# A change to a kernel

A Trainium2 kernel in raw Bass. Each change is traced through the code before it is run; then its result is given, and at the end why.

## The inputs

From the reference program:

~~~python
D_MODEL = 1024
BATCH = 1
SEQ = 256
DEPTH = 2
DEC_BATCH = 8
DEC_SEQ = 1
PAST_LEN = 1024
PAGE_SIZE = 128
N_EVEN = (DEPTH + 1) // 2
N_ODD = DEPTH // 2
MIX_WIDTH = D_MODEL
CONV_CH = MIX_WIDTH // 2
CONV_GROUPS = 8
CONV_W = 3
SGU_CH = MIX_WIDTH // 2
SGU_GROUPS = 4
SGU_GROUP_CH = SGU_CH // SGU_GROUPS
CHUNK = 128
N_HEADS = 16
HEAD_DIM = MIX_WIDTH // N_HEADS
N_KV_HEADS = 4
GROUP = N_HEADS // N_KV_HEADS
ROPE_DIM = HEAD_DIM // 4
ROPE_THETA = 500000.0
IDX_HEADS = 8
IDX_DIM = 64
IDX_ROPE_DIM = IDX_DIM // 4
TOPK_MAX = 256
Q_BLOCK = 64
D_FF = 256 * ((8 * D_MODEL // 3 + 255) // 256)
N_EXPERTS = 8
TOP_K = 2
D_EXPERT = D_MODEL
ALPHA = (2 * DEPTH) ** 0.25
BETA = (8 * DEPTH) ** -0.25
LN_EPS = 1e-5
EVEN_IN = 3 * CONV_CH + 2 * SGU_CH
EVEN_SPLITS = [CONV_CH, 2 * CONV_CH, 3 * CONV_CH, 3 * CONV_CH + SGU_CH]
Q_END = N_HEADS * HEAD_DIM
K_END = Q_END + N_KV_HEADS * HEAD_DIM
V_END = K_END + N_KV_HEADS * HEAD_DIM
QI_END = V_END + IDX_HEADS * IDX_DIM
~~~

The reference program's inputs, by name, type and shape:

~~~text
x_prompt: float32 [1, 256, 1024]
x_sample: float32 [8, 1, 1024]
cache_k: float32 [1, 80, 128, 4, 64]
cache_v: float32 [1, 80, 128, 4, 64]
cache_kidx: float32 [1, 80, 128, 64]
state_conv: float32 [1, 8, 2, 512]
page_table: int32 [8, 8]
ln1_g: float32 [2, 1024]
ln1_b: float32 [2, 1024]
ln2_g: float32 [2, 1024]
ln2_b: float32 [2, 1024]
w_in_even: float32 [1, 1024, 2560]
conv_w: float32 [1, 3, 512]
sgu_ln_g: float32 [1, 512]
sgu_ln_b: float32 [1, 512]
sgu_w: float32 [1, 4, 128, 128]
sgu_b: float32 [1, 4, 128]
w_out_even: float32 [1, 1024, 1024]
ffn_w1: float32 [1, 1024, 2816]
ffn_w3: float32 [1, 1024, 2816]
ffn_w2: float32 [1, 2816, 1024]
w_in_odd: float32 [1, 1024, 2120]
w_out_odd: float32 [1, 1024, 1024]
router_w: float32 [1, 1024, 8]
router_b: float32 [1, 8]
moe_w1: float32 [1, 8, 1024, 1024]
moe_w3: float32 [1, 8, 1024, 1024]
moe_w2: float32 [1, 8, 1024, 1024]
~~~

## The kernel

This version passes the check below. Parts that the changes do not touch are left out, as marked.

~~~python
from contextlib import ExitStack
import numpy as np
import concourse.bass as bass
from concourse import mybir
F32 = mybir.dt.float32
I32 = mybir.dt.int32
U32 = mybir.dt.uint32
ALU = mybir.AluOpType
ACT = mybir.ActivationFunctionType
AX = mybir.AxisListType.X
P = 128
D = 1024
KD = D // P
TP, TS = 256, 8
T = TP + TS
CH = 512
FF = 2816
KF = FF // P
NE = 8
CAP = 104
ROUNDS = -(-(TP + TS) // CAP)
TILES = [[t for t in range(3) if min(P * t + P, TP + TS) > CAP * r] for r in range(ROUNDS)]
SELS = [sum(len(x) for x in TILES[:r]) for r in range(ROUNDS)]
PAST, PAGE = 1024, 128
NPOOL = 80
NPG = PAST // PAGE
RUN = 8
TOPK_P, TOPK_S = 64, 256
ALPHA = 4.0 ** 0.25
EPS = 1e-5
NEG = -1e30
TAKEN = -3e38
NSLOT = 6
NB = 4
V_LN1G, V_LN1B, V_LN2G, V_LN2B, V_SG, V_SB, V_CW, NVEC = 0, 16, 32, 48, 64, 68, 72, 84
QI, KI, KK, VV, QQ = 0, 4, 5, 7, 9
ROPED = [QI, QI + 1, QI + 2, QI + 3, KI, KK, KK + 1] + [QQ + c for c in range(KD)]
class Count:
    def __init__(self, sem):
        self.sem, self.base, self.k, self.phase = sem, 0, 0, 0
    def inc(self, ins, by=1):
        ins.then_inc(self.sem, by)
        self.k += by
        return self.base + self.k
    def enter(self, i, per):
        self.start, self.per = self.base + self.k, per
        self.base, self.k, self.phase = self.start + i * per, 0, self.start
    def leave(self, n):
        assert self.k == self.per, (self.k, self.per)
        self.base, self.k = 0, self.start + n * self.per
        self.phase = 0
def build(nc, x_prompt, x_sample, cache_k, cache_v, cache_kidx, state_conv, page_table,
# ... lines 53 to 57 left out
    with ctx:
        ctx.enter_context(nc.allow_non_contiguous_dma(reason="small tables and packed vectors"))
        def sb(name, shape, dt=F32):
            return ctx.enter_context(nc.sbuf_tensor(name, shape, dt))
        def sem(name):
            return ctx.enter_context(nc.semaphore(name))
# ... lines 64 to 66 left out
        xT, rT = xw[:, :, 0:T], rw[:, :, 0:T]
# ... lines 68 to 72 left out
        square = sb("square", [P, 5, P])
# ... lines 74 to 122 left out
        ident = square[:, 0, :]
        rot = square[:, 1, :]
        swap = square[:, 2, :]
        before = square[:, 3, :]
        all1 = square[:, 4, :]
        ps = [ctx.enter_context(nc.psum_tensor(f"ps{i}", [P, 512], F32)) for i in range(8)]
        xtok = scr[:, 0:2048].rearrange("p (t d) -> p t d", t=2)
        xstok = scr[0:8, 2048:3072]
# ... lines 131 to 145 left out
        S = [scr[:, 2048 + 1024 * i:3072 + 1024 * i].rearrange("p (u h s) -> p u h s", u=2, h=2) for i in range(2)]
        PT = [scr[:, 4096 + 1024 * i:5120 + 1024 * i] for i in range(2)]
# ... lines 148 to 150 left out
        X = cache[:, 0:1032]
# ... lines 152 to 155 left out
        SS = slot[1][:, 0:1032]
# ... lines 157 to 165 left out
        pickq = tail[:, 650:682]
        flat2 = lambda a: a[:].rearrange("p c t -> p (c t)")
        kraw = [[flat2(a)[:, 1024 * i:1024 * i + 1024] for a in (rw, sqT) for i in range(2)],
                [slot[2][:, 1024 * i:1024 * i + 1024] for i in range(4)]]
        KT = [slot[s][:, :].rearrange("p (b j x) -> p b j x", b=4, j=2) for s in (3, 0)]
        vraw = [flat2(rw)[:, 0:2048], slot[2][:, 0:2048], flat2(sqT)[:, 0:2048], slot[2][:, 2048:4096],
                slot[3][:, 0:2048], slot[0][:, 0:2048], slot[3][:, 2048:4096], slot[0][:, 2048:4096]]
        flat = lambda a: a[:].rearrange("p c t -> p (c t)")
        xrow = flat(hT)[:, 0:3072].rearrange("p (t d) -> p t d", t=3)
        hg = flat(hT)[:, 3072:3072 + KD * CAP].rearrange("p (c s) -> p c s", c=KD)
        xgT = flat(hT)[:, 4000:4000 + KD * CAP].rearrange("p (c s) -> p c s", c=KD)
        xg = flat(rw)[0:CAP, 0:D]
        orow = flat(yT)[0:CAP, 0:D]
        sel = scr[:, 0:3 * NE * CAP].rearrange("p (t e s) -> p t e s", t=3, e=NE)
        res = scr[:, :].rearrange("p (t k d) -> p t k d", t=3, k=2)
        silug = silu[:].rearrange("p a t -> p (a t)")[:, 0:2 * CAP].rearrange("p (a s) -> p a s", a=2)
        def slab(s, k, n):
            return slot[s][:, 0:k * n].rearrange("p (k n) -> p k n", k=k)
        consts_in, x_in, even_in, idx_in = sem("consts_in"), sem("x_in"), sem("even_in"), sem("idx_in")
        slab_in = [sem(f"slab_in{s}") for s in range(NSLOT)]
        pool_consts, causal_w = sem("pool_consts"), sem("causal_w")
        group_done = sem("group_done")
        group_free = sem("group_free")
        silu_done = sem("silu_done")
        even_t, even_tc = sem("even_t"), sem("even_tc")
        sq_done = sem("sq_done")
        strips_done, part_done, rg_done = sem("strips_done"), sem("part_done"), sem("rg_done")
        fold_done, hid_done, biased = sem("fold_done"), sem("hid_done"), sem("biased")
        strip_ready = sem("strip_ready")
        stats_done, var_done, std_done = sem("stats_done"), sem("var_done"), sem("std_done")
        centred, x_ready = sem("centred"), sem("x_ready")
        vt_done, vt_copied = sem("vt_done"), sem("vt_copied")
        z_done, z_t, z_copied = sem("z_done"), sem("z_t"), sem("z_copied")
        rot_done, roped, cosd = sem("rot_done"), sem("roped"), sem("cosd")
        tok_t, tok_copied = sem("tok_t"), sem("tok_copied")
        dots_done, rel_done, rel_used = sem("dots_done"), sem("rel_done"), sem("rel_used")
        sc_clear = sem("sc_clear")
# ... lines 203 to 214 left out
        spt_done, spt_copied, sv_done, om_done = sem("spt_done"), sem("spt_copied"), sem("sv_done"), sem("om_done")
        so_t, so_done = sem("so_t"), sem("so_done")
        route_in, route_done, gate_e = sem("route_in"), sem("route_done"), sem("gate_e")
        xt_t, xt_copied, rows_stored = sem("xt_t"), sem("xt_copied"), sem("rows_stored")
        gathers_due, tokg_done = sem("gathers_due"), sem("tokg_done")
        chosen, counted, passes_ready = sem("chosen"), sem("counted"), sem("passes_ready")
        sel_ready, sel_done, cur_ready = sem("sel_ready"), sem("sel_done"), sem("cur_ready")
        xg_in, rowk_ready, gb_in = sem("xg_in"), sem("rowk_ready"), sem("gb_in")
        res_in = [sem(f"res_in{t}") for t in range(3)]
        zeros_ready, rows_cleared = sem("zeros_ready"), sem("rows_cleared")
        fvar, fstd, final_ready = sem("fvar"), sem("fstd"), sem("final_ready")
        even_stored, state_stored, kv_stored, y_stored = (
            sem("even_stored"), sem("state_stored"), sem("kv_stored"), sem("y_stored"))
        dchain, tchain = sem("dchain"), sem("tchain")
        block = ctx.enter_context(nc.Block())
        S_EIN, S_EOUT, S_UP, S_UPLAST = (0, 1, 2, 3, 4), (5, 0), (1, 2, 3, 4, 5), 0
        S_DOWN, S_OIN, S_OOUT = (1, 2, 3, 4), (5, None, 1, 2, 3), (4, 5)
        EIN_ORDER = (4, 1, 2, 3, 0)
        G_EIN = KD
        G_MIX = G_EIN + 20
        G_EOUT = G_MIX + 4
        G_UP = G_EOUT + KD
        G_DOWN = G_UP + 2 * KF
        G_OIN = G_DOWN + KD
        G_OOUT = G_OIN + 18
        G_XG = G_OOUT + KD
        G_MOE = G_XG + 2
        G_EXP = KD + 2 + 2
        kdim = "(k p) n -> p k n"
        def up_views(s):
            v = slot[s][:, :].rearrange("p (w k n) -> p w k n", w=2, k=KD)
            return v[:, 0], v[:, 1]
        @block.sync
        def _(sp):
            last = [None] * NSLOT
            def slot_free(s, value):
                if last[s] is not None:
                    sp.wait_ge(group_done, last[s])
                last[s] = value
            def load(s, dst, src):
                sp.dma_start(dst, src).then_inc(slab_in[s], 16)
            sp.dma_start(xtok, x_prompt[0].rearrange("(t p) d -> p t d", p=P)).then_inc(x_in, 16)
            sp.dma_start(xstok, x_sample[:, 0, :]).then_inc(x_in, 16)
            sp.dma_start(square[:], c_square.rearrange("a p q -> p a q")).then_inc(consts_in, 16)
            w = w_in_even[0].rearrange(kdim, p=P)
            for n, (s, c) in enumerate(zip(S_EIN, EIN_ORDER)):
                slot_free(s, G_EIN + 4 * (n + 1))
                load(s, slab(s, KD, 512), w[:, :, 512 * c:512 * c + 512])
            w = w_out_even[0].rearrange(kdim, p=P)
            for c, s in enumerate(S_EOUT):
                slot_free(s, G_EOUT + 4 * (c + 1))
                load(s, slab(s, KD, 512), w[:, :, 512 * c:512 * c + 512])
            w1, w3 = (w[0].rearrange(kdim, p=P) for w in (ffn_w1, ffn_w3))
            before = [last[s] for s in S_UP]
            with sp.Fori(0, 2) as i:
                for n, s in enumerate(S_UP):
                    sp.wait_ge(group_done, before[n] + i * (G_UP + 4 * (n + 1) - before[n]))
                    a, b = up_views(s)
                    load(s, a, w1[:, :, bass.ds(i * 1280 + n * 256, 256)])
                    load(s, b, w3[:, :, bass.ds(i * 1280 + n * 256, 256)])
            for n, s in enumerate(S_UP):
                last[s] = G_UP + 20 + 4 * (n + 1)
            slot_free(S_UPLAST, G_DOWN)
            a, b = up_views(S_UPLAST)
            load(S_UPLAST, a, w1[:, :, 2560:2816])
            load(S_UPLAST, b, w3[:, :, 2560:2816])
            w2 = ffn_w2[0].rearrange("(u k p) n -> p u k n", p=P, u=2)
            before = [last[s] for s in S_DOWN]
            with sp.Fori(0, 2) as i:
                for n, s in enumerate(S_DOWN):
                    sp.wait_ge(group_done, before[n] + i * (G_DOWN + 2 * (n // 2 + 1) - before[n]))
                    load(s, slab(s, 11, 256), w2[:, n % 2, :, bass.ds(i * 512 + (n // 2) * 256, 256)])
            for n, s in enumerate(S_DOWN):
                last[s] = G_DOWN + 4 + 2 * (n // 2 + 1)
            w = w_in_odd[0].rearrange(kdim, p=P)
            slot_free(S_OIN[0], G_OIN + 4)
            load(S_OIN[0], slab(S_OIN[0], KD, 512), w[:, :, 1536:2048])
            sp.dma_start(kiw[:, :, 0:64], w[:, :, 2048:2112]).then_inc(kiw_in, 16)
            sp.dma_start(kiw[:, :, 64:136], w[:, :, 2048:2120]).then_inc(kiw_in, 16)
            slot_free(S_OIN[2], G_OIN + 10)
            load(S_OIN[2], slab(S_OIN[2], KD, 512), w[:, :, 1024:1536])
            for c in range(2):
                slot_free(S_OIN[3 + c], G_OIN + 14 + 4 * c)
                v = slab(S_OIN[3 + c], KD, 512)
                for i in range(4):
                    for a in range(2):
# ... lines 301 to 313 left out
            def load_expert(s, e):
                if s < 4:
                    for v, w in zip(up_views(s), (moe_w1[0], moe_w3[0])):
                        src = w[bass.ds(e, 1), :, 256 * s:256 * s + 256]
                        load(s, v, src.rearrange("e (k p) n -> p (e k) n", p=P))
                else:
                    src = moe_w2[0][bass.ds(e, 1), :, 512 * (s - 4):512 * (s - 4) + 512]
                    load(s, slab(s, KD, 512), src.rearrange("e (k p) n -> p (e k) n", p=P))
# ... lines 322 to 341 left out
            with sp.Fori(1, n) as i:
                for s in range(NSLOT):
                    sp.wait_ge(group_done, G_MOE + (i - 1) * G_EXP + (2 * (s + 1) if s < 4 else KD + 2 + s - 3))
                    load_expert(s, i % NE)
            for t in range(3):
# ... lines 347 to 354 left out
        def _(pool):
# ... lines 356 to 366 left out
            for dst, src in ((vecraw[0:16], ln1_g.rearrange("l (c p) -> (l c) p", p=P)),
# ... lines 368 to 377 left out
                             (w00[:, 1, :], sgu_b[0, :, 0:1].rearrange("g a -> a g").to_broadcast([P, 4]))):
                pool.dma_start(dst, src).then_inc(even_in, 16)
                n += 1
            assert n == 12
            pool.dma_start(rope[:], c_rope.rearrange("a p t -> p a t")).then_inc(idx_in, 16)
            pool.dma_start(pick[:], c_pick[0:8, :]).then_inc(idx_in, 16)
            pool.dma_start(sg[:], c_pick[8:9, :].rearrange("a p -> p a")).then_inc(idx_in, 16)
            pool.dma_start(wrt[:], router_w[0].rearrange("(k p) e -> p k e", p=P)).then_inc(idx_in, 16)
            pool.dma_start(wrb[:], router_b).then_inc(idx_in, 16)
            for pg in range(NPG):
                src = page_table[:, pg:pg + 1].rearrange("b a -> a b").to_broadcast([16, TS])
                pool.dma_start(idx[16 * pg:16 * pg + 16, 0, :], src).then_inc(idx_in, 16)
            pool.dma_start(digit[:], c_digit[:, :]).then_inc(idx_in, 16)
            pool.wait_ge(even_in, 16 * 12)
            pool.affine_select(out=wsr, in_=wsr, pattern=[[0, 4], [-1, P]], compare_op=ALU.is_ge, fill=0.0,
                               base=0, channel_multiplier=1).then_inc(causal_w, 1)
# ... lines 394 to 399 left out
            def gather_k(n, j):
                pool.indirect_dma_start(out=kraw[n % 2][j], out_offset=None, in_=krows,
                                        in_offset=off(1 + n // 2, 2 * j + n % 2)).then_inc(k_in[n % 2][j], 16)
            def gather_v(b):
                pool.indirect_dma_start(out=vraw[b], out_offset=None, in_=vrows,
                                        in_offset=off(0, b)).then_inc(v_in[b % 2], 16)
            def cosine(q, group):
                if q < 4:
                    pool.wait_ge(biased, 4)
                else:
                    pool.wait_ge(group_free, G_OIN + group + 1)
                if q >= 2:
                    pool.wait_ge(roped, q - 1)
                n = ROPED[q]
                pool.tensor_tensor((mean, rstd)[q % 2][:], hT[:, n, :], rope[:, 0, :], ALU.mult).then_inc(cosd, 1)
# ... lines 415 to 449 left out
            pool.wait_ge(xt_copied, 6)
            pool.dma_start(x_rows[0:TP, :].rearrange("(t p) d -> p t d", p=P), xrow[:, 0:2, :]).then_inc(rows_stored, 16)
            pool.dma_start(x_rows[TP:T, :], xrow[0:8, 2, :]).then_inc(rows_stored, 16)
            def gather_x(now):
                pool.wait_ge(cur_ready, now)
                pool.sem_inc(gathers_due, 1)
                pool.indirect_dma_start(out=xg, out_offset=None, in_=x_rows,
                                        in_offset=bass.IndirectOffsetOnAxis(ap=curi[0:CAP, 0:1].bitcast(U32), axis=0)
                                        ).then_inc(xg_in, 16)
# ... lines 459 to 478 left out
        def _(pe):
            done = Count(group_done)
            loads = [Count(s) for s in slab_in]
            got = [0]
            def arrived(s, by=16):
                loads[s].k += by
                pe.wait_ge(slab_in[s], loads[s].base + loads[s].k)
            def bank():
                g = done.base + done.k
                if done.phase + done.k >= NB:
                    pe.wait_ge(group_free, g - (NB - 1))
                return ps[(done.phase + done.k) % NB]
            def group(lhs, rhs, n, m=P, ready=None, mid=None):
                out = bank()[0:m, 0:T]
                for k in range(n):
                    if mid and k == n // 2:
                        mid()
                    if ready:
                        pe.wait_ge(*ready(k))
                    mm = pe.matmul(out, lhs(k), rhs(k), start=(k == 0), stop=(k == n - 1))
                done.inc(mm)
            def stats(c, n, src, sq, ready):
                if c == 0 and got[0]:
                    pe.wait_ge(var_done, got[0])
                pe.wait_ge(*ready)
                squares[0] += 1
                pe.wait_ge(sq_done, squares[0])
                pe.matmul(ps[4][:, 0:T], ones[:], src[:, c, :], start=(c == 0), stop=(c == n - 1))
                mm = pe.matmul(ps[5][:, 0:T], ones[:], sq[:, c, :], start=(c == 0), stop=(c == n - 1))
                if c == n - 1:
                    mm.then_inc(stats_done, 1)
                    got[0] += 1
            squares = [0]
            def strips(c, src, ready):
                if c == 1:
                    pe.wait_ge(var_done, got[0])
                pe.wait_ge(*ready)
                squares[0] += 2
                pe.wait_ge(sq_done, squares[0])
                for a, (v, k) in enumerate(((src, c - 1), (sqT, c - 1), (src, c), (sqT, c))):
                    mm = pe.matmul(ps[4][32 * a:32 * a + 32, 0:T], ones[:, 0:32], v[:, k, :],
                                   start=(c == 1), stop=(c == KD - 1))
                if c == KD - 1:
                    mm.then_inc(strips_done, 1)
            def totals():
                got[0] += 1
                pe.wait_ge(strip_ready, 1)
                pe.wait_ge(part_done, got[0] - 1)
                pe.matmul(ps[4][:, 0:T], strip[:, 0:1].to_broadcast([P, P]), var[:], start=True, stop=True)
                pe.matmul(ps[5][:, 0:T], strip[:, 1:2].to_broadcast([P, P]), var[:], start=True,
                          stop=True).then_inc(stats_done, 1)
            def opening(blocks, raw, scaled, g0, scaled0):
                for i, lhs in enumerate(blocks):
                    out = bank()[:, 0:T + 2]
                    for k in range(KD):
                        if i == 0:
                            if k == KD - 2:
                                strips(KD - 1, raw, (group_free, g0 + KD))
                            pe.wait_ge(rg_done, scaled0 + k + 1)
                        if i == 1 and k == 1:
                            totals()
                        mm = pe.matmul(out, lhs(k), scaled[:, k, :], start=(k == 0), stop=(k == KD - 1))
                    done.inc(mm)
            def proj_with_stats(slots, rhs, g0, by=16):
                for n, s in enumerate(slots):
                    arrived(s, by)
                    for j in range(4):
                        c = 4 * n + j
                        group(lambda k: slab(s, KD, 512)[:, k, P * j:P * j + P], rhs, KD)
                        if c:
                            stats(c - 1, KD, rT, sqT, (group_free, g0 + c))
                stats(KD - 1, KD, rT, sqT, (group_free, g0 + KD))
            x = lambda k: xT[:, k, :]
            y = lambda k: yT[:, k, :]
            pe.wait_ge(consts_in, 16)
            pe.wait_ge(x_in, 32)
            for c in range(KD):
                b = bank()
                for t in range(2):
                    pe.transpose(b[:, P * t:P * t + P], xtok[:, t, P * c:P * c + P], ident)
                done.inc(pe.transpose(b[:, TP:T], xstok[:, P * c:P * c + P], square[0:8, 0, 0:8]))
            pe.wait_ge(group_free, KD)
            for n, s in enumerate(S_EIN):
                arrived(s)
                for j in range(4):
                    group(lambda k: slab(s, KD, 512)[:, k, P * j:P * j + P], x, KD)
                if n == 1:
                    pe.wait_ge(even_in, 16 * 12)
                    pe.wait_ge(causal_w, 1)
                    pe.wait_ge(pool_consts, 8)
                    pe.transpose(ps[6][:, 0:NVEC], vecraw, square[0:NVEC, 0, 0:NVEC])
                    for c in range(4):
                        mm = pe.transpose(ps[6][:, 128 + 16 * c:144 + 16 * c], str_[:, P * c:P * c + P], square[0:16, 0, 0:16])
                    mm.then_inc(even_t, 1)
                    for g in range(4):
                        mm = pe.transpose(ps[7][:, P * g:P * g + P], wsr[:, g, :], ident)
                    mm.then_inc(even_t, 1)
                    for c in range(4):
                        stats(c, 4, hT[:, 16:20, :], sqT, (group_free, G_EIN + c + 1))
                if n == 3:
                    pe.wait_ge(x_ready, 4)
                    pe.wait_ge(even_tc, 2)
                    for t in range(2):
                        for c in range(4):
                            mm = pe.transpose(ps[6 + t][:, P * c:P * c + P], hT[:, 16 + c, P * t:P * t + P], ident)
                    mm.then_inc(vt_done, 1)
            pe.wait_ge(vt_copied, 1)
            for g in range(4):
                b = bank()
                for t in range(2):
                    pe.matmul(b[:, P * t:P * t + P], vtok[:, t, P * g:P * g + P], wsT[:, g, :], start=True, stop=False)
                    mm = pe.matmul(b[:, P * t:P * t + P], one8[0:1, :], sgb[:, P * g:P * g + P], start=False, stop=True)
                done.inc(mm)
            pe.wait_ge(z_done, 1)
            for c in range(4):
                mm = pe.transpose(ps[6][0:10, P * c:P * c + P], zlast[:, c, :], ident)
            mm.then_inc(z_t, 1)
            for c in range(4):
                mm = pe.transpose(ps[7][0:8, P * c:P * c + P], hT[:, 16 + c, TP:T], ident)
            mm.then_inc(z_t, 1)
            pe.wait_ge(group_free, G_EOUT)
            for n, sl in enumerate(S_EOUT):
                arrived(sl)
                for j in range(4):
                    c = 4 * n + j
                    group(lambda k: slab(sl, KD, 512)[:, k, P * j:P * j + P], y, KD)
                    if c in (2, 4, 6):
                        strips(c - 1, rT, (group_free, G_EOUT + c))
            def up(s, by=32, first=False):
                arrived(s, by)
                for j in range(2):
                    for a, v in enumerate(up_views(s)):
                        ready = (lambda k: (x_ready, 4 + k + 1)) if first and j == 0 and a == 0 else None
                        group(lambda k: v[:, k, P * j:P * j + P], lambda k: rT[:, k, :], KD, ready=ready)
# ... lines 613 to 618 left out
            for i in range(2):
                for pair in range(2):
# ... lines 621 to 623 left out
                    for j in range(2):
# ... lines 625 to 636 left out
                        mm.then_inc(ki_t, 1)
            pe.wait_ge(idx_in, 16 * 14)
            turned = []
            def rotate(n, g):
                q = len(turned)
                if q < 4:
                    pe.wait_ge(biased, q + 1)
                else:
                    pe.wait_ge(group_free, G_OIN + g + 1)
                if q:
                    pe.wait_ge(roped, q)
                pe.matmul(ps[4][:, 0:T], rot, hT[:, n, :], start=True, stop=True).then_inc(rot_done, 1)
                turned.append(n)
            def oin(w, j, m=P, ready=None, mid=None):
                group(lambda k: w[:, k, P * j:P * j + m], x, KD, m=m, ready=ready, mid=mid)
            def tally(s):
                pe.wait_ge(ge_done, s + 1)
                pe.matmul(ps[7][:, 288 + s:289 + s], bdiag, sst[:, 1:2], start=True, stop=True).then_inc(tally_done, 1)
            def dots(u):
                t, c0 = u // 2, 2 * (u % 2)
                L = P * (t + 1)
# ... lines 658 to 712 left out
            for i in range(KD):
# ... lines 714 to 730 left out
                if i == 5:
# ... lines 732 to 734 left out
                    for t in range(2):
                        pe.transpose(ps[6][:, 64 * t:64 * t + 64], hT[0:64, KI, P * t:P * t + P], square[0:64, 0, 0:64])
                    pe.transpose(ps[6][0:8, 128:192], hT[0:64, KI, TP:T], square[0:64, 0, 0:64]).then_inc(tok_t, 1)
            rotate(QQ + 7, 17)
            assert turned == ROPED, turned
            def k_unit(n, jj, j):
                i = 8 * n + 4 * jj + j
                if jj == 0:
                    pe.wait_ge(k_in[n % 2][j], 16 * (n // 2 + 1))
                if i >= 2:
                    pe.wait_ge(k_copied, i - 1)
                for r in range(4):
                    mm = pe.transpose(ps[i % 2][:, P * r:P * r + P],
                                      kraw[n % 2][j][:, 256 * r + P * jj:256 * r + P * jj + P], ident)
                mm.then_inc(k_t, 1)
            def k_logits(n, jj):
                hf, par = n // 2, n % 2
                pe.wait_ge(k_copied, 8 * n + 4 * jj + 4)
                for j in range(4):
                    mm = pe.matmul(ps[2 + hf][32 * j:32 * j + 32, :],
                                   qw[:, jj, 2 * j + par, 16 - 16 * par:48 - 16 * par], KT[par][:, j, jj, :],
                                   start=(par == 0 and jj == 0), stop=(par == 1 and jj == 1))
                mm.then_inc(k_mm, 1)
            def logits(u):
                t, c0 = u // 4, 2 * (u % 4)
                L = P * (t + 1)
                for half in range(2):
                    if u:
                        pe.wait_ge(lg_read, 2 * (u - 1) + half + 1)
                    for c in range(2):
                        mm = pe.matmul(ps[4 + half][:, 256 * c:256 * c + L],
                                       hT[64 * half:64 * half + 64, QQ + c0 + c, P * t:P * t + P],
                                       hT[64 * half:64 * half + 64, KK + c0 // 4, 0:L], start=True, stop=True)
                    mm.then_inc(lg_done, 1)
            def probs_t(u, half):
                t = u // 4
                nb = t + 1
                v = 2 * u + half
                pe.wait_ge(prob_done, v + 1)
                if v:
                    pe.wait_ge(pt_copied, v)
                for c in range(2):
                    for k in range(nb):
                        mm = pe.transpose(ps[6][:, P * (c * nb + k):P * (c * nb + k) + P],
                                          S[u % 2][:, half, c, P * k:P * k + P], ident)
                mm.then_inc(pt_done, 1)
# ... lines 781 to 797 left out
            def sample_values(par):
                pe.wait_ge(v_in[par], 64)
                for r in range(RUN):
                    for j in range(4):
                        pe.matmul(ps[2 + par][32 * j:32 * j + 32, 0:256], PTs[:, r, 32 * j:32 * j + 32],
                                  vraw[2 * j + par][:, 256 * r:256 * r + 256], start=(r == 0), stop=False)
                pe.matmul(ps[2 + par][:, 0:256], PTs[0:8, 8, :], kvs[0:8, 256:512],
                          start=False, stop=True).then_inc(sv_done, 1)
# ... lines 806 to 841 left out
            for u in range(4, 8):
# ... lines 843 to 848 left out
                if u == 5:
                    pe.wait_ge(sexp_done, 1)
                    for a in range(2):
                        for r in range(4):
                            pe.transpose(ps[a][:, P * r:P * r + P], SS[:, 512 * a + P * r:512 * a + P * r + P], ident)
                    pe.transpose(ps[3][0:8, 0:P], SS[:, 1024:1032], ident).then_inc(spt_done, 1)
                if u == 6:
                    pe.wait_ge(spt_copied, 3)
# ... lines 857 to 898 left out
            def places(r):
                for e in range(NE):
                    out = ps[(6, 7, 6)[r]][0:CAP, 2 * e:2 * e + 2]
                    for n, t in enumerate(TILES[r]):
                        m = P if t < 2 else 8
                        if e == 0:
                            pe.wait_ge(sel_ready, SELS[r] + n + 1)
                        mm = pe.matmul(out, sel[0:m, t, e, :], tg[0:m, t, e, :], start=(n == 0), stop=(t == 2))
                mm.then_inc(sel_done, 1)
# ... lines 908 to 913 left out
            def gathered():
                for a in range(2):
                    b = bank()
                    for c in range(4):
                        mm = pe.transpose(b[:, CAP * c:CAP * c + CAP], xg[:, P * (4 * a + c):P * (4 * a + c) + P],
                                          square[0:CAP, 0, 0:CAP])
                    done.inc(mm)
            pe.wait_ge(xg_in, 16)
            gathered()
            with pe.Fori(0, n) as i:
                done.enter(i, G_EXP)
                for s in range(NSLOT):
                    loads[s].enter(i, 32 if s < 4 else 16)
                pe.wait_ge(group_free, done.base)
                for s in range(4):
                    arrived(s, 32)
                    for j in range(2):
                        b = bank()
                        for a, v in enumerate(up_views(s)):
                            for k in range(KD):
                                mm = pe.matmul(b[:, CAP * a:CAP * a + CAP], v[:, k, P * j:P * j + P], xgT[:, k, :],
                                               start=(k == 0), stop=(k == KD - 1))
                        done.inc(mm)
                pe.wait_ge(xg_in, 16 * (i + 2))
                gathered()
                pe.wait_ge(group_free, done.base + KD)
                for s in (4, 5):
                    arrived(s)
                    b = bank()
                    for k in range(KD):
                        mm = pe.matmul(b[0:CAP, :], hg[:, k, :], slab(s, KD, 512)[:, k, :],
                                       start=(k == 0), stop=(k == KD - 1))
                    done.inc(mm)
                for s in range(NSLOT):
                    loads[s].leave(n)
                done.leave(n)
        @block.scalar
        def _(act):
            norms, cen = [0], [0]
            def squares(n, src, ready):
                for c in range(n):
                    act.wait_ge(ready[0], ready[1] + c + 1)
                    act.activation(sqT[:, c, :], src[:, c, :], ACT.Square).then_inc(sq_done, 1)
            def ki_copy(b):
                act.wait_ge(ki_t, b + 1)
                act.copy(kiT[:, b], ps[6 + b % 2][:, :]).then_inc(ki_copied, 1)
            def open_norm(raw, scaled, g0, g, b, beside=None):
                act.mul(scaled[:, :, T], vec[:, g:g + KD], -1.0)
                act.copy(scaled[:, :, T + 1], vec[:, b:b + KD])
                for c in range(KD):
                    act.wait_ge(group_free, g0 + c + 1)
                    act.activation(sqT[:, c, :], raw[:, c, :], ACT.Square).then_inc(sq_done, 1)
                    act.activation(scaled[:, c, 0:T], raw[:, c, :], ACT.Identity,
                                   scale=vec[:, g + c:g + c + 1]).then_inc(rg_done, 1)
                    if beside:
                        beside(c)
            def norm(n, dst, src, g, b, between=None):
                norms[0] += 1
                act.wait_ge(var_done, norms[0])
                act.activation(rstd[:], var[:], ACT.Sqrt, bias=eps[:, 0:1]).then_inc(std_done, 1)
                for c in range(n):
                    cen[0] += 1
                    act.wait_ge(centred, cen[0])
                    act.activation(dst[:, c, :], src[:, c, :], ACT.Identity, scale=vec[:, g + c:g + c + 1],
                                   bias=vec[:, b + c:b + c + 1]).then_inc(x_ready, 1)
                    if between:
                        between(c)
            def silus(m):
                if m < 2:
                    act.wait_ge(fold_done, 2 * m + 1)
                    act.activation(silu[:, m, :], silu[:, m, :], ACT.Silu,
                                   bias=fc[:, 4 * m + 1:4 * m + 2]).then_inc(silu_done, 1)
                    return
                act.wait_ge(group_done, G_UP + 2 * m + 1)
                if m < 4:
                    act.wait_ge(hid_done, m - 1)
                else:
                    act.wait_ge(group_free, G_UP + 2 * m - 2)
                act.activation(silu[:, m % 2, :], ps[(G_UP + 2 * m) % NB][:, 0:T], ACT.Silu).then_inc(silu_done, 1)
# ... lines 993 to 1007 left out
            def bias_qi(i):
                act.wait_ge(fold_done, 4 + i + 1)
                act.activation(hT[:, QI + i, :], hT[:, QI + i, :], ACT.Identity,
                               bias=fc[:, 2 * i + 1:2 * i + 2]).then_inc(biased, 1)
# ... lines 1012 to 1014 left out
            def evac(i, dst):
                act.wait_ge(group_done, G_OIN + i + 1)
                act.copy(dst, ps[(G_OIN + i) % NB][:, 0:T]).then_inc(group_free, 1)
            def relus(u):
                L = P * (u // 2 + 1)
                for half in range(2):
                    v = 2 * u + half
                    act.wait_ge(dots_done, v + 1)
                    if v >= 2:
                        act.wait_ge(rel_used, v - 1)
                    src = ps[5 + half][:, :].rearrange("p (c s) -> p c s", c=2)[:, :, 0:L]
                    act.activation(rel[half][:, :, 0:L], src, ACT.Relu, scale=0.125).then_inc(rel_done, 1)
# ... lines 1027 to 1060 left out
            def k_copy(n, jj, j):
                i = 8 * n + 4 * jj + j
                act.wait_ge(k_t, i + 1)
                if n >= 2:
                    act.wait_ge(k_mm, 2 * (n - 2) + jj + 1)
                act.copy(KT[n % 2][:, j, jj, :], ps[i % 2][:, :]).then_inc(k_copied, 1)
            def exps(u, half):
                L = P * (u // 4 + 1)
                act.wait_ge(lg_read, 2 * u + half + 1)
                for c in range(2):
                    col = 4 * (u % 2) + 2 * half + c
                    row_ = S[u % 2][:, half, c, 0:L]
                    ins = act.activation(row_, row_, ACT.Exp, bias=stat[:, col:col + 1], scale=0.125,
                                         accum_out=stat[:, 8 + col:9 + col])
                ins.then_inc(exp_done, 1)
            def probs_by_key(u, half):
                n = 256 * (u // 4 + 1)
                v = 2 * u + half
                act.wait_ge(pt_done, v + 1)
                if v >= 2:
                    act.wait_ge(o_done, v - 1)
                act.copy(PT[v % 2][:, 0:n], ps[6][:, 0:n]).then_inc(pt_copied, 1)
            def heads_out(u):
                t, c0 = u // 4, 2 * (u % 4)
                act.wait_ge(o_done, 2 * (u + 1))
                act.copy(yT[:, c0:c0 + 2, P * t:P * t + P],
                         ps[7][:, 0:256].rearrange("p (c q) -> p c q", c=2)).then_inc(o_copied, 1)
# ... lines 1088 to 1149 left out
        def _(dve):
            V = nc.vector
# ... lines 1152 to 1154 left out
            def mark(ins):
                return chain.inc(ins)
            def link(ins):
                dve.wait_ge(dchain, chain.inc(ins))
            def filled(ahead=0):
                dve.wait_ge(group_done, free.base + free.k + 1 + ahead)
                return ps[(free.phase + free.k + ahead) % NB]
            def residual(n, out, x):
                for c in range(n):
                    free.inc(V.scalar_tensor_tensor(out=out[:, c, :], in0=x[:, c, :], scalar=ALPHA,
                                                    in1=filled()[:, 0:T], op0=ALU.mult, op1=ALU.add))
            folds, parts = [0], [0]
            def fold_a(i, dst):
                b = filled()
                link(V.tensor_copy(fc[:, 2 * i:2 * i + 2], b[:, T:T + 2]))
                free.inc(V.scalar_tensor_tensor(out=dst, in0=mean[:], scalar=fc[:, 2 * i:2 * i + 1],
                                                in1=b[:, 0:T], op0=ALU.mult, op1=ALU.add))
            def fold_b(dst):
                dve.wait_ge(group_free, free.k)
                V.tensor_tensor(dst, dst, rstd[:], ALU.mult).then_inc(fold_done, 1)
                folds[0] += 1
            def fold(i, dst):
                fold_a(i, dst)
                fold_b(dst)
# ... lines 1179 to 1206 left out
                                       op0=ALU.mult, op1=ALU.subtract).then_inc(var_done, 1)
                dve.wait_ge(std_done, norms[0])
                link(V.reciprocal(rstd[:], rstd[:]))
                at = [mark(V.tensor_tensor(src[:, 0, :], src[:, 0, :], mean[:], ALU.subtract))]
                for c in range(n):
                    if c + 1 < n:
                        at.append(mark(V.tensor_tensor(src[:, c + 1, :], src[:, c + 1, :], mean[:], ALU.subtract)))
                    dve.wait_ge(dchain, at[c])
                    V.tensor_tensor(src[:, c, :], src[:, c, :], rstd[:], ALU.mult).then_inc(centred, 1)
            V.memset(silu[:], 0.0).then_inc(zeros_ready, 1)
            link(V.memset(strip[:], 0.0))
            for row in range(4):
                ins = V.memset(strip[32 * row:32 * row + 1, row % 2:row % 2 + 1], 1.0)
            ins.then_inc(strip_ready, 1)
            V.memset(lgr[:], 0.0)
            V.memset(place[:], 0.0)
            V.memset(fin[:], 1.0)
            V.memset(tokg[:], 0.0)
            for c in range(KD):
                free.inc(V.tensor_copy(xT[:, c, :], filled()[:, 0:T]))
            dve.wait_ge(group_free, KD)
            V.memset(zext[:, :, 0:2], 0.0)
            for c in range(4):
                free.inc(V.tensor_copy(hT[:, 16 + c, :], filled()[:, 0:T]))
            for c in range(4):
                free.inc(V.tensor_copy(hT[:, 4 + c, :], filled()[:, 0:T]))
            dve.wait_ge(even_t, 1)
            V.tensor_copy(vec[:], ps[6][:, 0:NVEC])
            V.tensor_copy(stT, ps[6][:, 128:192].rearrange("p (c n) -> p c n", c=4)).then_inc(even_tc, 1)
            dve.wait_ge(even_t, 2)
            V.tensor_copy(wsT, ps[7][:, :].rearrange("p (g i) -> p g i", g=4)).then_inc(even_tc, 1)
            norm(4, hT[:, 16:20, :])
            dve.wait_ge(idx_in, 16 * 14)
            link(V.tensor_copy(idxf[:], idx[:, 0, :]))
            link(V.tensor_scalar(idxf[:], idxf[:], float(PAGE // RUN), sg[:, 0:1], ALU.mult, ALU.add))
            V.tensor_copy(idx[:, 0, :], idxf[:])
            V.tensor_scalar(idx[:, 1, :], idxf[:], 2.0, None, ALU.mult)
            V.tensor_scalar(idx[:, 2, :], idxf[:], 2.0, 1.0, ALU.mult, ALU.add).then_inc(idx_done, 1)
            dve.wait_ge(even_tc, 2)
            dve.wait_ge(group_free, free.k)
            w_ = lambda j, c: vec[:, V_CW + 4 * j + c:V_CW + 4 * j + c + 1]
            for c in range(4):
                b = filled()
                mark(V.tensor_tensor(zext[:, c, 2:258], b[:, 0:TP], hT[:, 4 + c, 0:TP], ALU.mult))
                free.inc(V.tensor_tensor(zlast[:, c, 2:10], b[:, TP:T], hT[:, 4 + c, TP:T], ALU.mult))
                dve.wait_ge(group_free, free.k)
                mark(V.tensor_scalar(cst, zext[:, c, 2:258], w_(2, c), None, ALU.mult))
                link(V.tensor_scalar(css, zlast[:, c, 2:10], w_(2, c), None, ALU.mult))
                mark(V.scalar_tensor_tensor(out=cst, in0=zext[:, c, 1:257], scalar=w_(1, c), in1=cst,
                                            op0=ALU.mult, op1=ALU.add))
                link(V.scalar_tensor_tensor(out=css, in0=stT[:, c, 1:16:2], scalar=w_(1, c), in1=css,
                                            op0=ALU.mult, op1=ALU.add))
                mark(V.scalar_tensor_tensor(out=hT[:, 8 + c, 0:TP], in0=zext[:, c, 0:256], scalar=w_(0, c), in1=cst,
                                            op0=ALU.mult, op1=ALU.add))
                link(V.scalar_tensor_tensor(out=hT[:, 8 + c, TP:T], in0=stT[:, c, 0:16:2], scalar=w_(0, c), in1=css,
                                            op0=ALU.mult, op1=ALU.add))
            V.tensor_copy(zlast[:, :, 0:2], zext[:, :, 256:258]).then_inc(z_done, 1)
# ... lines 1264 to 1272 left out
            for g in range(4):
# ... lines 1274 to 1277 left out
                free.inc(V.tensor_tensor(yT[:, 4 + g, TP:T], css, hT[:, 12 + g, TP:T], ALU.mult))
                dve.wait_ge(group_free, free.k)
            dve.wait_ge(z_t, 1)
            V.tensor_copy(zrow, ps[6][0:10, :]).then_inc(z_copied, 1)
# ... lines 1282 to 1285 left out
            def open_hidden(m):
                dve.wait_ge(silu_done, m + 1)
                dve.wait_ge(fold_done, folds[0])
                V.scalar_tensor_tensor(out=hT[:, m, :], in0=hT[:, m, :], scalar=fc[:, 4 * m + 3:4 * m + 4],
                                       in1=silu[:, m, :], op0=ALU.add, op1=ALU.mult).then_inc(hid_done, 1)
            def up_step(c):
                if c == 3:
                    fold(1, hT[:, 0, :])
                if c == 5:
                    fold(2, silu[:, 1, :])
                if c == 6:
                    open_hidden(0)
                if c == 7:
                    fold(3, hT[:, 1, :])
                    open_hidden(1)
            open_norm(rT, silu[:, 0, :], up_step)
            def hidden(m, dst):
                filled(1)
                b = ps[(free.phase + free.k + 1) % NB]
                free.inc(V.tensor_tensor(dst, silu[:, m % 2, :], b[:, 0:T], ALU.mult), 2)
# ... lines 1306 to 1321 left out
            def turn():
                q = ropes[0]
                n = ROPED[q]
                dve.wait_ge(rot_done, q + 1)
                link(V.tensor_tensor(var[:], ps[4][:, 0:T], rope[:, 1, :], ALU.mult))
                dve.wait_ge(cosd, q + 1)
                V.tensor_tensor(hT[:, n, :], (mean, rstd)[q % 2][:], var[:], ALU.add).then_inc(roped, 1)
                ropes[0] += 1
# ... lines 1330 to 1332 left out
            V.tensor_copy(wrow.rearrange("h (b q) -> h b q", b=8),
                          wiT[:, TP:T].unsqueeze(2).to_broadcast([8, 8, 16])).then_inc(wrow_done, 1)
            for q in range(4):
                turn()
# ... lines 1337 to 1350 left out
            def weigh(u):
                t, c0 = u // 2, 2 * (u % 2)
                L = P * (t + 1)
# ... lines 1354 to 1366 left out
            def select(t, rounds):
                L = P * (t + 1)
                dst = work[:, t, 0:L]
                for i in rounds:
                    src = dst if i else sc[:, t, 0:L]
                    link(V.max(out=mx8p[:], in_=src))
                    link(V.match_replace(out=dst, in_to_replace=mx8p[:], in_values=src, imm_value=TAKEN))
                if i == TOPK_P // 8 - 1:
                    link(V.scalar_tensor_tensor(out=dst, in0=dst, scalar=TAKEN / 2, in1=tri[:, 256 - L:256],
                                                op0=ALU.is_gt, op1=ALU.max))
            kx, ki, kt = key[:, 0:1], key[:, 1:2], key[:, 2:3]
            junk = SS
            def radix(s):
                thr = kt.bitcast(F32) if s else thr0
                link(V.tensor_scalar(relB[:, 0:1032], X, thr, 0.0, ALU.is_ge, ALU.add, accum_out=sst[:, 0:1]))
                V.tensor_scalar(sst[:, 1:2], sst[:, 0:1], lim, None, ALU.is_ge).then_inc(ge_done, 1)
# ... lines 1383 to 1420 left out
            def masked_logits(u):
                t = u // 4
                L = P * (t + 1)
# ... lines 1424 to 1436 left out
            def probs(u):
                L = P * (u // 4 + 1)
                for half in range(2):
                    dve.wait_ge(exp_done, 2 * u + half + 1)
                    col = 4 * (u % 2) + 2 * half
                    link(V.reciprocal(stat[:, 16 + col:18 + col], stat[:, 8 + col:10 + col]))
                    for c in range(2):
                        row_ = S[u % 2][:, half, c, 0:L]
                        ins = V.tensor_scalar(row_, row_, stat[:, 16 + col + c:17 + col + c], None, ALU.mult)
                    ins.then_inc(prob_done, 1)
# ... lines 1447 to 1526 left out
            def sel_round(r):
                if r:
                    dve.wait_ge(sel_done, r)
                for t in TILES[r]:
                    m = P if t < 2 else 8
                    V.tensor_tensor(sel[0:m, t], iotac[0:m, CAP * r:CAP * r + CAP].unsqueeze(1).to_broadcast([m, NE, CAP]),
                                    place[0:m, t, :].unsqueeze(2).to_broadcast([m, NE, CAP]),
                                    ALU.is_equal).then_inc(sel_ready, 1)
            def places(r):
                dve.wait_ge(sel_done, r + 1)
                V.tensor_copy(tokg[0:CAP, NE * r:NE * r + NE, :],
                              ps[(6, 7, 6)[r]][0:CAP, 0:2 * NE].rearrange("p (e a) -> p e a", a=2)).then_inc(tokg_done, 1)
                dve.wait_ge(tokg_done, r + 1)
            def current(i):
                V.tensor_copy(curi[0:CAP, :], tokg[0:CAP, bass.ds(i, 1), 0]).then_inc(cur_ready, 1)
# ... lines 1542 to 1567 left out
            def gathered():
                for a in range(2):
                    free.inc(V.tensor_copy(xgT[:, 4 * a:4 * a + 4, :],
                                           filled()[:, 0:4 * CAP].rearrange("p (c s) -> p c s", c=4)))
            gathered()
            dve.wait_ge(group_free, free.k)
            with dve.Fori(0, n) as i:
                free.enter(i, G_EXP)
# ... lines 1576 to 1586 left out
                for a in range(2):
                    b = filled()
                    free.inc(V.tensor_scalar(orow[:, 512 * a:512 * a + 512], b[0:CAP, :], curg[0:CAP, 1:2], None,
                                             ALU.mult))
                dve.wait_ge(group_free, free.base + free.k)
                chain.leave(n)
                silus.leave(n)
                free.leave(n)
            tail = Count(tchain)
            then = lambda ins: dve.wait_ge(tchain, tail.inc(ins))
            dve.wait_ge(gb_in, 32)
            def centre(t):
# ... lines 1599 to 1610 left out
            def scale(t):
                m = P if t < 2 else 8
                a = res[0:m, t, 0, :]
                dve.wait_ge(fstd, t + 1)
                then(V.reciprocal(fin[0:m, t, 15:16], fin[0:m, t, 14:15]))
                V.scalar_tensor_tensor(out=a, in0=a, scalar=fin[0:m, t, 15:16], in1=cache[0:m, D:2 * D],
                                       op0=ALU.mult, op1=ALU.add).then_inc(final_ready, 1)
# ... lines 1618 to 1621 left out
    square = np.zeros((5, P, P), np.float32)
    square[0] = np.eye(P)
# ... lines 1624 to 1627 left out
    square[2] = np.roll(np.eye(P), 64, axis=0)
    square[3] = np.triu(np.ones((P, P)), 1)
    square[4] = 1.0
# ... lines 1631 to 1666 left out
INPUTS = ["x_prompt", "x_sample", "cache_k", "cache_v", "cache_kidx", "state_conv", "page_table",
# ... lines 1668 to 1670 left out
OUTPUTS = [(1, TP, D), (TS, 1, D), (1, 1, TP, 4, 64), (1, 1, TP, 4, 64), (1, 1, TP, 64), (1, 1, 2, CH),
           (1, TS, 1, 4, 64), (1, TS, 1, 4, 64), (1, TS, 1, 64), (1, TS, 2, CH), (1, TS, 1, CH)]
def kernel(**inputs):
# ... lines 1674 to 1678 left out
    args = [nc.dram_tensor(name, a.shape, mybir.dt.from_np(a.dtype), kind="ExternalInput").ap()
            for name, a in arrays.items()]
    scratch = [nc.dram_tensor(name, shape, F32, kind="Internal").ap()
               for name, shape in (("x_rows", (T, D)), ("r_rows", (ROUNDS * NE * CAP, D)))]
    args += scratch
    args += [nc.dram_tensor(f"out_{i}", shape, F32, kind="ExternalOutput").ap() for i, shape in enumerate(OUTPUTS)]
# ... lines 1685 to 1688 left out
~~~

## The check

Each version is built for the chip and then run in the instruction-level simulator with its race detector on. The run must end, and the outputs must be finite and agree with the reference within bounds. A version can fail by a data race, a semaphore race, a deadlock, NaN or inf, wrong values, a read of memory that it has not written, or a refusal by the build. The simulator fills memory that was never written with NaN and refuses most reads of bytes that still belong to an earlier tile. The race detector takes semaphore waits and drains, with what follows from them, as order. Queue order serves between TensorE's matmuls and transposes, except in the row-tile case below; on another engine it does not order a compute instruction's write after an earlier compute instruction's read, whatever the distance. It also counts as data races, when nothing orders them, two engines on one PSUM bank and 32-partition quadrant, reads included; two matmuls from different row tiles of one tiling mode into one bank and quadrant; and two Pool instructions in which different Q7 cores both read or both write the same 16 partitions, the cores being counted from each operand's start partition. A wait on an engine's compute instruction covers its earlier compute instructions. Most reads of SBUF or PSUM bytes last written under another tensor's name are refused, padding included.

## Change 1, to the kernel above

~~~diff
--- before.py
+++ after.py
@@ -181,7 +181,10 @@
         silug = silu[:].rearrange("p a t -> p (a t)")[:, 0:2 * CAP].rearrange("p (a s) -> p a s", a=2)
         def slab(s, k, n):
             return slot[s][:, 0:k * n].rearrange("p (k n) -> p k n", k=k)
-        consts_in, x_in, even_in, idx_in = sem("consts_in"), sem("x_in"), sem("even_in"), sem("idx_in")
+        consts_in, even_in, idx_in = sem("consts_in"), sem("even_in"), sem("idx_in")
+        ident_in, xs_in, x_in = sem("ident_in"), sem("xs_in"), [sem(f"x_in{t}") for t in range(2)]
+        first_in = sem("first_in")
+        xs_t, xs_copied = sem("xs_t"), sem("xs_copied")
         slab_in = [sem(f"slab_in{s}") for s in range(NSLOT)]
         pool_consts, causal_w = sem("pool_consts"), sem("causal_w")
         group_done = sem("group_done")
@@ -230,7 +233,7 @@
         S_EIN, S_EOUT, S_UP, S_UPLAST = (0, 1, 2, 3, 4), (5, 0), (1, 2, 3, 4, 5), 0
         S_DOWN, S_OIN, S_OOUT = (1, 2, 3, 4), (5, None, 1, 2, 3), (4, 5)
         EIN_ORDER = (4, 1, 2, 3, 0)
-        G_EIN = KD
+        G_EIN = KD // 2
         G_MIX = G_EIN + 20
         G_EOUT = G_MIX + 4
         G_UP = G_EOUT + KD
@@ -253,13 +256,18 @@
                 last[s] = value
             def load(s, dst, src):
                 sp.dma_start(dst, src).then_inc(slab_in[s], 16)
-            sp.dma_start(xtok, x_prompt[0].rearrange("(t p) d -> p t d", p=P)).then_inc(x_in, 16)
-            sp.dma_start(xstok, x_sample[:, 0, :]).then_inc(x_in, 16)
-            sp.dma_start(square[:], c_square.rearrange("a p q -> p a q")).then_inc(consts_in, 16)
+            sp.dma_start(ident, c_square[0]).then_inc(ident_in, 16)
+            for t in range(2):
+                sp.dma_start(xtok[:, t, :], x_prompt[0, P * t:P * t + P, :]).then_inc(x_in[t], 16)
             w = w_in_even[0].rearrange(kdim, p=P)
             for n, (s, c) in enumerate(zip(S_EIN, EIN_ORDER)):
                 slot_free(s, G_EIN + 4 * (n + 1))
-                load(s, slab(s, KD, 512), w[:, :, 512 * c:512 * c + 512])
+                if n:
+                    load(s, slab(s, KD, 512), w[:, :, 512 * c:512 * c + 512])
+                else:
+                    sp.dma_start(slab(s, KD, 512)[:, :, 0:256], w[:, :, 512 * c:512 * c + 256]).then_inc(first_in, 16)
+                    load(s, slab(s, KD, 512)[:, :, 256:512], w[:, :, 512 * c + 256:512 * c + 512])
+                    sp.dma_start(square[:, 1:5, :], c_square[1:5].rearrange("a p q -> p a q")).then_inc(consts_in, 16)
             w = w_out_even[0].rearrange(kdim, p=P)
             for c, s in enumerate(S_EOUT):
                 slot_free(s, G_EOUT + 4 * (c + 1))
@@ -550,19 +558,32 @@
                 stats(KD - 1, KD, rT, sqT, (group_free, g0 + KD))
             x = lambda k: xT[:, k, :]
             y = lambda k: yT[:, k, :]
-            pe.wait_ge(consts_in, 16)
-            pe.wait_ge(x_in, 32)
-            for c in range(KD):
+            pe.wait_ge(ident_in, 16)
+            for q in range(4):
                 b = bank()
                 for t in range(2):
-                    pe.transpose(b[:, P * t:P * t + P], xtok[:, t, P * c:P * c + P], ident)
-                done.inc(pe.transpose(b[:, TP:T], xstok[:, P * c:P * c + P], square[0:8, 0, 0:8]))
-            pe.wait_ge(group_free, KD)
+                    if q == 0:
+                        pe.wait_ge(x_in[t], 16)
+                    for c in range(2):
+                        mm = pe.transpose(b[:, 256 * c + P * t:256 * c + P * t + P],
+                                          xtok[:, t, 256 * q + P * c:256 * q + P * c + P], ident)
+                done.inc(mm)
+                if q == 0:
+                    pe.wait_ge(xs_in, 16)
+                    for c in range(KD):
+                        mm = pe.transpose(ps[4][:, 8 * c:8 * c + 8], xstok[:, P * c:P * c + P], square[0:8, 0, 0:8])
+                    mm.then_inc(xs_t, 1)
+            pe.wait_ge(xs_copied, 1)
+            pe.wait_ge(group_free, 4)
             for n, s in enumerate(S_EIN):
-                arrived(s)
                 for j in range(4):
+                    if n == 0 and j == 0:
+                        pe.wait_ge(first_in, 16)
+                    if j == (2 if n == 0 else 0):
+                        arrived(s)
                     group(lambda k: slab(s, KD, 512)[:, k, P * j:P * j + P], x, KD)
                 if n == 1:
+                    pe.wait_ge(consts_in, 16)
                     pe.wait_ge(even_in, 16 * 12)
                     pe.wait_ge(causal_w, 1)
                     pe.wait_ge(pool_consts, 8)
@@ -949,6 +970,7 @@
                 done.leave(n)
         @block.scalar
         def _(act):
+            act.dma_start(xstok, x_sample[:, 0, :]).then_inc(xs_in, 16)
             norms, cen = [0], [0]
             def squares(n, src, ready):
                 for c in range(n):
@@ -1222,9 +1244,12 @@
             V.memset(place[:], 0.0)
             V.memset(fin[:], 1.0)
             V.memset(tokg[:], 0.0)
-            for c in range(KD):
-                free.inc(V.tensor_copy(xT[:, c, :], filled()[:, 0:T]))
-            dve.wait_ge(group_free, KD)
+            for q in range(4):
+                free.inc(V.tensor_copy(xT[:, 2 * q:2 * q + 2, 0:TP], filled()[:, :].rearrange("p (c t) -> p c t", c=2)))
+                if q == 0:
+                    dve.wait_ge(xs_t, 1)
+                    V.tensor_copy(xT[:, :, TP:T], ps[4][:, 0:64].rearrange("p (c b) -> p c b", c=KD)).then_inc(xs_copied, 1)
+            dve.wait_ge(group_free, 4)
             V.memset(zext[:, :, 0:2], 0.0)
             for c in range(4):
                 free.inc(V.tensor_copy(hT[:, 16 + c, :], filled()[:, 0:T]))
~~~

### Trace

1. Hunks in order.
- Semaphores: `x_in` becomes a list of two; `ident_in`, `xs_in`, `first_in`, `xs_t`, `xs_copied` are new.
- `G_EIN` goes from 8 to 4, and every later `G_` constant built on it drops by 4.
- Sync: `square` arrives in two DMAs (plane 0, planes 1 to 4), `xtok` in two, and the first slab in two column halves.
- PE: eight opening groups become four of 512 columns; the sample transposes go to `ps[4]`; `arrived(s)` for n=0 moves to j=2; `consts_in` moves to n==1.
- ACT: a DMA of `xstok` is its first instruction.
- DVE: four double copies, plus one copy from `ps[4]` to `xT[:, :, TP:T]`.

2. Opening groups, indices. For q=0, bank 0 gets t=0 columns 0:128 (c=0) and 256:384 (c=1), then t=1 columns 128:256 and 384:512. All 512 fp32 of the 2 KiB bank are written. Sources are `xtok[:, t, 0:128]` and `[128:256]`. DVE views the bank as `"p (c t) -> p c t", c=2`, so c=0 is columns 0:256, both token tiles, and goes to `xT[:, 0, 0:256]`. For q=2 the sources begin at 512 and 640 and the destination is chunks 4 and 5; for q=3 they begin at 768 and 896 for chunks 6 and 7. Shapes are [P, 2, 256] on both sides. No column is read unwritten.

3. Sample columns. `xstok[:, P*c:P*c+P]` is [8, 128] with an 8x8 identity, giving [128, 8] in `ps[4][:, 8*c:8*c+8]`, columns 0:64 over c=0..7. DVE reads `ps[4][:, 0:64]` as (c, b) with c=8 and writes [P, 8, 8] into `xT[:, :, 256:264]`. The read stays inside the written columns. Could a start flag in one transpose spoil another? The Trainium skill's PSUM page states that `first_mm` clears the written-bits of the bank and not the data; nothing accumulates here, so all eight blocks stand.

4. `ps[4]` conflicts. DVE reads it after `dve.wait_ge(xs_t, 1)`, and the increment sits on the last transpose. The next printed PE write to it is `stats(0, ...)` at n==1, after `pe.wait_ge(xs_copied, 1)`. While DVE reads bank 4, PE writes banks 1 to 3, which are other banks. The eight 8-row transposes all start at partition 0, so they share a row position. The access pair closes on `xs_copied`.

5. Does the opening handshake block? PE closes group 0 (`group_done`=1), waits `xs_in`, transposes, raises `xs_t`, and continues with q=1..3; `bank()` waits nothing, since `done.phase + done.k` is 0 to 3. DVE waits `group_done` 1, copies (`group_free`=1), waits `xs_t`, copies (`xs_copied`=1), then waits `group_done` 2, 3, 4. ACT issues its DMA before any wait. PE then needs `xs_copied` 1 and `group_free` 4; both arrive. No cycle.

6. Writes to `xT` against later reads. PE's first weight group reads `xT` over all 264 columns after both waits. For DVE's own later reads, `dve.wait_ge(group_free, 4)` waits on the copy of q=3, and a wait on an engine's compute instruction covers its earlier compute instructions, the sample copy included.

7. Counts and banks. First weight group: `done.k`=4, g=4, bank 4 % 4 = 0, and the wait is `group_free` >= 1, already met by 4. DVE next calls `filled()` with `free.k`=4: wait `group_done` 5, bank 0. The shift is 4, a multiple of `NB`, so every formula such as `ps[(G_UP + 2 * m) % NB]` keeps its bank. G_MIX=24, G_EOUT=28, G_UP=36; PE's own count is 4+20=24 after the even input, 28 after the four mixing groups, 36 after the even output. These agree. `stats(c, 4, ..., (group_free, G_EIN + c + 1))` asks for 5 to 8, and the DVE copies to `hT[:, 16 + c, :]` produce exactly 5 to 8.

8. Slots. `slot_free(0, G_EIN + 4)` sets last[0]=8; PE's groups 5 to 8 are the four of n=0. The later slot 0 load waits `group_done` 8. In the up loop, i=0 waits `before[n]` and i=1 waits G_UP + 4(n+1) = 40 for n=0, which matches the moved constant. In the expert loop `done.enter` starts from the accumulated total and G_MOE carries the same shift.

9. First slab. Columns 0:256 increment `first_in`; columns 256:512 increment `slab_in[0]` by 16. j=0 waits `first_in` 16 and j=0, 1 read columns 0:256. At j=2 `arrived(0)` waits 16, then columns 256:512 are read. For n=1..4, `arrived` comes at j=0. Could the two halves fill one another's semaphore? They use different semaphores, and `loads[0].k` still gains 16, so the next slot 0 wait is 32 as before. The rewrite of the slot follows group 8, which follows both waits.

10. `square`. The first identity read follows `ident_in` 16. Planes 1 to 4 are first needed by `rot`, long after n==1, where `pe.wait_ge(consts_in, 16)` now stands. The transposes at n==1 use plane 0 alone. The two DMAs write disjoint planes, so they need no mutual order. The sync queue issues them without a PE dependency: `slot_free` finds None for all five first slots.

11. `xtok` and `xstok`. Each `xtok[:, t, :]` half has its own semaphore, awaited at q==0 before its first transpose; q=1..3 follow on the same engine. `xstok` is written by an ACT-issued DMA, legal as HWDGE, and awaited through `xs_in` 16 (the Trainium skill's DMA page says only the full 16 means all data has landed). Later reuse of `scr`: does a DVE write such as the `zext` memset overtake a transpose? It comes after `group_free` 4, hence after `group_done` 4, whose instruction follows all opening transposes, the sample ones included.

12. Legality and unseen lines. The new PSUM reads are on DVE with fp32, one PSUM input each; PE writes fp32 to one bank per transpose. Six semaphores are added. Unprinted lines that might name `x_in` or a literal group number, notably in the ACT body around `open_norm` and `norm`, cannot be read; the printed ones outside the diff use `G_` names or running counts.

13. Weighing. No fault is found. The riskiest new access is the DVE read of `ps[4]` ahead of the later `stats` writes, closed by `pe.wait_ge(xs_copied, 1)`; next is the split slab, closed by `first_in` and the j==2 `arrived`. The forecast is that the check passes, with the left-out lines as the remaining doubt.

Verdict before the run: it passes the check (chance of passing: 88 in 100).

### Result

The version passed the check. It also gave the right result on a Trainium2 chip.

## Why change 1 passed

A near version failed with a semaphore race:

~~~text
SemaphoreRace: PE (I-623) waits for semaphore $109 slab_in0 >= 16, which can be met by SP (I-55) (incremented it to 16) and also by SP (I-56) (incremented it to 32): on hardware the wait may pass after either.
~~~

From that version to this one:

~~~diff
--- before.py
+++ after.py
@@ -184,4 +184,5 @@
         consts_in, even_in, idx_in = sem("consts_in"), sem("even_in"), sem("idx_in")
         ident_in, xs_in, x_in = sem("ident_in"), sem("xs_in"), [sem(f"x_in{t}") for t in range(2)]
+        first_in = sem("first_in")
         xs_t, xs_copied = sem("xs_t"), sem("xs_copied")
         slab_in = [sem(f"slab_in{s}") for s in range(NSLOT)]
@@ -262,8 +263,9 @@
             for n, (s, c) in enumerate(zip(S_EIN, EIN_ORDER)):
                 slot_free(s, G_EIN + 4 * (n + 1))
-                for a in range(2):
-                    load(s, slab(s, KD, 512)[:, :, 256 * a:256 * a + 256],
-                         w[:, :, 512 * c + 256 * a:512 * c + 256 * a + 256])
-                if n == 0:
+                if n:
+                    load(s, slab(s, KD, 512), w[:, :, 512 * c:512 * c + 512])
+                else:
+                    sp.dma_start(slab(s, KD, 512)[:, :, 0:256], w[:, :, 512 * c:512 * c + 256]).then_inc(first_in, 16)
+                    load(s, slab(s, KD, 512)[:, :, 256:512], w[:, :, 512 * c + 256:512 * c + 512])
                     sp.dma_start(square[:, 1:5, :], c_square[1:5].rearrange("a p q -> p a q")).then_inc(consts_in, 16)
             w = w_out_even[0].rearrange(kdim, p=P)
@@ -576,5 +578,7 @@
             for n, s in enumerate(S_EIN):
                 for j in range(4):
-                    if j % 2 == 0:
+                    if n == 0 and j == 0:
+                        pe.wait_ge(first_in, 16)
+                    if j == (2 if n == 0 else 0):
                         arrived(s)
                     group(lambda k: slab(s, KD, 512)[:, k, P * j:P * j + P], x, KD)
~~~

The change could most easily have broken where the first slab now arrives as two column halves that PE awaits separately. The halves count on different semaphores: columns 0:256 do `.then_inc(first_in, 16)`, and columns 256:512 go through `load`, which increments `slab_in[0]`. For n=0, PE waits `pe.wait_ge(first_in, 16)` at j=0 and calls `arrived(s)` at j=2, so each wait has a single DMA that can meet it.

In the near version both halves went through `load`, so two SP DMAs in flight raised `slab_in0` to 16 and to 32. The message names this: PE's wait for `slab_in0 >= 16` can be met by I-55 and also by I-56. The deciding rule is in the message, and the Trainium skill's DMA page agrees: two DMAs in flight on one semaphore can fill each other's count, so a wait for 16 may pass before the first half has landed. PE could then read columns that have not landed; that is the likely effect on a chip, not run.

Other slots' pairs, such as the up-projection's two loads, also share a semaphore, but there `up(s, by=32, first=False)` calls `arrived(s, by)`, which waits for the full sum. The simulator passed this version, and a separate chip run gave the right result.

The trace in hindsight. Step 9 decided it: "They use different semaphores", with 16 still added to `slab_in[0]`.

Step 12 is right in "Six semaphores are added": the diff adds `ident_in`, `xs_in`, `first_in`, `xs_t`, `xs_copied` and turns one `x_in` into two, so seven are created and one is removed, a net of six.

The pass settles the doubt in step 12 about left-out lines naming `x_in` or a literal group number. Step 11 rested partly on unseen aliases of `scr`.

To carry over. When one load is split so that its first half can be used early, check that each half has its own semaphore, that the wait asks for the sum of both, or that the second half's increment is ordered after the wait for the first or after the first half's increment.
